# A change to a kernel

A Trainium2 kernel in raw Bass. Each change is traced through the code before it is run; then its result is given, and at the end why.

## The inputs

From the reference program:

~~~python
D_MODEL = 1024
BATCH = 1
SEQ = 1024
DEPTH = 1
DEC_BATCH = 8
DEC_SEQ = 4
PAST_LEN = 2048
PAGE_SIZE = 128
NORM_EPS = 1e-6
SSD_D_INNER = D_MODEL
SSD_HEAD_DIM = 64
SSD_N_HEADS = SSD_D_INNER // SSD_HEAD_DIM
SSD_N_GROUPS = 4
SSD_D_STATE = 128
SSD_CONV = 4
SSD_CHUNK = 128
SSD_CONV_DIM = SSD_D_INNER + 2 * SSD_N_GROUPS * SSD_D_STATE
ATT_WINDOWS = (128, 512, 2048)
ATT_DILATIONS = (1, 4, 16)
ATT_N_GROUPS = 3
ATT_HEADS = 8
ATT_HEAD_DIM = 64
ATT_WIDTH = ATT_HEADS * ATT_HEAD_DIM
ROPE_DIM = ATT_HEAD_DIM // 4
ROPE_THETA = 500000.0
MEM_LEN = 256
MEM_HEADS = 4
MEM_HEAD_DIM = 128
MEM_WIDTH = MEM_HEADS * MEM_HEAD_DIM
N_BRANCHES = 3
IN_SIZES = (SSD_D_INNER, SSD_CONV_DIM, SSD_N_HEADS, ATT_N_GROUPS * 3 * ATT_WIDTH, ATT_WIDTH, MEM_WIDTH, MEM_WIDTH, N_BRANCHES * D_MODEL)
D_IN_PROJ = sum(IN_SIZES)
NEG_INF = -1e30
kernel_name = 'hybrid_ssd_dilated_attn_decoder_step'
~~~

The reference program's inputs, by name, type and shape:

~~~text
x_prompt: float32 [1, 1024, 1024]
x_sample: float32 [8, 4, 1024]
mem_prompt: float32 [1, 256, 1024]
cache_win128_kv: float32 [8, 128, 2, 8, 64]
cache_win512_kv: float32 [8, 512, 2, 8, 64]
cache_win2048_kv: float32 [8, 2048, 2, 8, 64]
cache_mem_kv: float32 [8, 256, 2, 4, 128]
state_conv: float32 [8, 3, 2048]
state_ssm: float32 [8, 16, 64, 128]
norm_in_w: float32 [1024]
w_in: float32 [1024, 12304]
conv_w: float32 [4, 2048]
conv_b: float32 [2048]
dt_bias: float32 [16]
a_log: float32 [16]
d_skip: float32 [16]
ssd_norm_w: float32 [1024]
mem_norm_w: float32 [1024]
w_mem_kv: float32 [1024, 1024]
w_br_ssd: float32 [1024, 1024]
w_br_att: float32 [512, 1024]
w_br_mem: float32 [512, 1024]
w_out: float32 [1024, 1024]
norm_f_w: float32 [1024]
~~~

## The kernel

This version passes the check below. Parts that the changes do not touch are left out, as marked.

~~~python
from contextlib import ExitStack
import numpy as np
import concourse.bass as bass
from concourse import mybir
F32 = mybir.dt.float32
F32R = mybir.dt.float32r
ALU = mybir.AluOpType
ACT = mybir.ActivationFunctionType
AX = mybir.AxisListType.X
P = 128
D = 1024
KT8 = D // P
SEQ = 1024
NB = SEQ // P
BS, TS = 8, 4
NS = BS * TS
TOK = SEQ + NS
MEM = 256
HEADS, HD = 8, 64
AW = HEADS * HD
MH, MD = 4, 128
GROUPS = ((128, 1), (512, 4), (2048, 16))
NG = len(GROUPS)
SH, SP, SG, SN = 16, 64, 4, 128
CONV = 4
CD = D + 2 * SG * SN
C_Z, C_XBC, C_DT = 0, D, D + CD
C_QKV = C_DT + SH
C_ZATT = C_QKV + NG * 3 * AW
C_QMEM = C_ZATT + AW
C_ZMEM = C_QMEM + MH * MD
C_GATE = C_ZMEM + MH * MD
EPS = 1e-6
CW = 256
THIRD = TOK // 3
OROW = AW + 2 * HEADS
HROW = OROW // 2
HH = HEADS // 2
NFT = 48
FT_XBC, FT_GATE, FT_QMEM, FT_ZMEM = 0, 16, 40, 44
def constants():
    i = np.arange(P)
    ident = (i[:, None] == i[None, :]).astype(np.float32)
    neg = np.float32(-1e30)
    prev = np.where(i[None, :] >= i[:, None], np.float32(0), neg)
    diag = np.where(i[None, :] <= i[:, None], np.float32(0), neg)
    same = (i[:, None] % 2) == (i[None, :] % 2)
    two = np.where(same & (i[None, :] <= i[:, None]), np.float32(0), neg)
    upper = (i[:, None] <= i[None, :]).astype(np.float32)
    pos = np.zeros((P, 3 * NB + 1), np.int64)
    for b in range(NB):
        pos[:, b] = P * b + i
        pos[:, NB + b] = b // 2 + 4 * (P * (b % 2) + i)
        pos[:, 2 * NB + b] = 8 * i + b
    pos[:, 3 * NB] = 2048 + i % TS
    inv = np.power(np.float32(500000.0), -np.arange(8, dtype=np.float32) * np.float32(2.0) / np.float32(16))
    ang = pos.astype(np.float32)[:, :, None] * inv[None, None, :].astype(np.float32)
    cos, sin = np.cos(ang).astype(np.float32), np.sin(ang).astype(np.float32)
    rope = np.concatenate([cos, cos, -sin, sin], -1).reshape(P, -1)
    s = np.arange(P)
    upper_s = ((s[:, None] // TS == s[None, :] // TS) & (s[:, None] <= s[None, :])).astype(np.float32)[:, :NS]
    same_b = (s[:, None] // TS == np.arange(BS)[None, :]).astype(np.float32)
    same_s = (s[:, None] // TS == np.arange(NS)[None, :] // TS).astype(np.float32)
    ones = np.ones((P, P), np.float32)
    t_of = (i // HEADS) % TS
    old = np.where(i[None, :] >= t_of[:, None], np.float32(0), neg)
    new = []
    for half in range(2):
        b_of = 4 * half + i // 32
        kb, kt = np.arange(NS) // TS, np.arange(NS) % TS
        mine = kb[None, :] == b_of[:, None]
        new.append(np.where(mine & (kt[None, :] <= t_of[:, None]), np.float32(0), neg))
        new.append(np.where(mine & (kt[None, :] == t_of[:, None]), np.float32(0), neg))
    eq = lambda x, n: (x[:, None] == np.arange(n)[None, :]).astype(np.float32)
    r32 = i % 32
    live = (r32 < TS * MH)[:, None]
    head_att, tok_att = eq(i % HEADS, HEADS), eq(i // HEADS, NS // 2)
    head_mem, tok_mem = eq(r32 % MH, MH) * live, eq(TS * (i // 32) + r32 // MH, NS // 2) * live
    parts = dict(ident=ident, prev=prev, diag=diag, two=two, upper=upper, rope=rope, upper_s=upper_s,
                 same_b=same_b, same_s=same_s, ones=ones, old=old, new=np.concatenate(new, 1),
                 head_att=head_att, tok_att=tok_att, head_mem=head_mem, tok_mem=tok_mem)
    at, offset = {}, 0
    for name, a in parts.items():
        at[name] = (offset, offset + a.shape[1])
        offset += a.shape[1]
    return np.ascontiguousarray(np.concatenate(list(parts.values()), 1), dtype=np.float32), at
CONST, CONST_AT = constants()
NCONST = CONST.shape[1]
NAMES = ['x_prompt', 'x_sample', 'mem_prompt', 'cache_win128_kv', 'cache_win512_kv', 'cache_win2048_kv',
         'cache_mem_kv', 'state_conv', 'state_ssm', 'norm_in_w', 'w_in', 'conv_w', 'conv_b', 'dt_bias', 'a_log',
         'd_skip', 'ssd_norm_w', 'mem_norm_w', 'w_mem_kv', 'w_br_ssd', 'w_br_att', 'w_br_mem', 'w_out', 'norm_f_w']
N_MEM_FILL, N_TAIL_FILL, N_SAMPLE_FILL = 8, 2, 9
PASSES = ((1, 4),)
PASS_AT = {1: 0}
def plan():
    chunks, sched = [], []
    def chunk(kind, detail, src, col):
        chunks.append((kind, detail, src, col))
        return len(chunks) - 1
# ... lines 100 to 121 left out
    def unit(*u):
        units.append(u)
        return len(units) - 1
    def beside(todo, fillers):
        steps = []
        for n in fillers:
            steps += [[s] for s in project(n) + [("split", n)]]
        return around(todo, steps)
    def heads_steps(qkv):
        steps, waiting = [], []
        for n in qkv:
            kind = chunks[n][0]
            for t in range(NB + 1):
                now = [waiting.pop(0)] if len(waiting) >= 3 or (kind == "v" and waiting) else []
                steps.append(now + [("tok", n, t)])
                if kind != "v" and t < NB:
                    waiting.append(("turn", n, t))
            steps.append([("split", n)])
        return steps
    def around(todo, steps):
        groups = []
        for i in range(len(todo) + 1):
            cur, old = todo[i:i + 1], todo[i - 1:i] if i else []
            groups.append([("scores", a) for a in cur] + [("ptrans", a) for a in old])
            groups.append([("softmax", a) for a in cur])
            groups.append([("pv", a) for a in old])
        return spread(groups, steps)
    def spread(groups, steps):
        out, done = [], 0
        for i, g in enumerate(groups):
            out += g
            upto = len(steps) * (i + 1) // len(groups)
            for step in steps[done:upto]:
                out += step
            done = upto
        return out
# ... lines 158 to 173 left out
    def take(k):
        got = []
        for _ in range(k):
            if fill_src:
                got.append(chunk(*fill_src.pop(0)))
        return got
# ... lines 180 to 195 left out
    def gate_steps(k):
        steps = []
        for n in take(k):
            steps += [[s] for s in project(n) + [("split", n)]]
        return steps
# ... lines 201 to 266 left out
def build_program(nc, io, outs):
# ... lines 268 to 326 left out
    def half_free(g, h):
        return n_mem if g == 0 else first_att[g - 1, h] + NB
# ... lines 329 to 337 left out
    def place_of(u, k):
        return (k - sum(u >= at for at in perm_at.values()) % 2) % KT8
    with ExitStack() as ctx:
        def sem(name):
            return ctx.enter_context(nc.semaphore(name))
        def sb(stack, name, shape, dt=F32):
            return stack.enter_context(nc.sbuf_tensor(name, shape, dt))
        def dram(name, shape):
            return nc.dram_tensor(name, shape, F32, kind="Internal").ap()
# ... lines 347 to 349 left out
        qkv_s = dram("qkv_sample", [2, NS, NG * 3 * AW])
        orow = [dram(f"o_rows{g}", [SEQ, OROW]) for g in range(NG)]
        yT = dram("y_T", [16, P, TOK])
        tailT = dram("tail_T", [16, P, 35])
        accT = dram("acc_T", [KT8, P, TOK])
        bank = [ctx.enter_context(nc.psum_tensor(f"bank{i}", [P, 512], F32)) for i in range(8)]
        con = sb(ctx, "con", [P, NCONST])
        def table(name):
            a, b = CONST_AT[name]
            return con[:, a:b]
        w_raw = sb(ctx, "w_raw", [P, KT8, CW])
        w_hi = sb(ctx, "w_hi", [P, 2, KT8, CW], F32R)
        w_lo = sb(ctx, "w_lo", [P, 2, KT8, CW], F32R)
        small = sb(ctx, "small", [P, 64])
        dtv = sb(ctx, "dtv", [P, 9 * SH])
        hrow = sb(ctx, "hrow", [P, 3, SH])
        stage = ExitStack()
# ... lines 367 to 379 left out
        stage = ExitStack()
# ... lines 381 to 388 left out
        stage = ExitStack()
        yBh = sb(stage, "y_s_hi", [P, KT8, TOK], F32R)
        stage.close()
        stage = ExitStack()
        orows = sb(stage, "orows", [P, NB + 1, D])
        stage.close()
        stage = ExitStack()
# ... lines 396 to 401 left out
        area = ExitStack()
# ... lines 403 to 410 left out
        area = ExitStack()
# ... lines 412 to 416 left out
        area = ExitStack()
        QT = sb(area, "QT", [P, 4, SEQ])
        KTt = sb(area, "KT", [P, 4, SEQ])
        V = sb(area, "V", [P, NB, AW])
        area.close()
        area = ExitStack()
# ... lines 423 to 429 left out
        NRING = 6
        area = ExitStack()
# ... lines 432 to 449 left out
        area = ExitStack()
# ... lines 451 to 453 left out
        yy = sb(area, "yy", [P, D])
        yo = sb(area, "yo", [P, D])
        yst = sb(area, "yst", [P, KT8, P])
        skip = sb(area, "skip", [P, D])
        ssdw = sb(area, "ssdw", [P, D])
        sc = sb(area, "sc", [P, 10, 9 * SH])
        yraw = sb(area, "yraw", [P, TOK])
        yst2 = sb(area, "yst2", [P, KT8, NS])
        yoT = sb(area, "yoT", [P, KT8, NS])
        area.close()
        area = ExitStack()
        yBl = sb(area, "y_s_lo", [P, KT8, TOK], F32R)
        gate2 = sb(area, "gate2", [P, TOK])
        acc2 = sb(area, "acc2", [P, TOK])
        yraw2 = sb(area, "yraw2", [P, TOK])
        acc1 = sb(area, "acc1", [P, TOK])
        area.close()
        area = ExitStack()
# ... lines 472 to 530 left out
        def wsrc(n):
            _, _, src, col = chunks[n]
            if src == "att+mem":
                halves = [io["w_br_att"][:, col:col + CW], io["w_br_mem"][:, col:col + CW]]
            else:
                halves = [io[src][512 * i:512 * i + 512, col:col + CW] for i in range(2)]
            return [a.rearrange("(k p) n -> p k n", p=P) for a in halves]
        def token_cols(buf, k, g, b):
            if g == 2 and PASSES[PASS_AT.get(2, 0)][1] == 4:
                lo = 2 * P * (b % 4) + b // 4
                return buf[:, k, lo:lo + 2 * P - 1:2]
            return buf[:, k, P * b:P * b + P]
        def kv_rows(g, b, kv, c0, n):
            out = outs[2 + g].rearrange("a t s h d -> (a t) s (h d)")[:, kv, c0:c0 + n]
            if g == 0:
                return [(0, P, out)] if b == NB - 1 else []
            if g == 1:
                return [(0, P, out.rearrange("(i r) c -> r i c", r=4)[b // 2])] if b % 2 else []
            return [(0, P, out.rearrange("(i r) c -> r i c", r=8)[b])]
        def perm_pairs(i, buf, spare):
            at = range(KT8) if i % 2 == 0 else range(KT8 - 1, -1, -1)
            steps = [(buf[:, a, :], buf[:, b, :].bitcast(F32)) for a, b in zip(at, at[1:])]
            return steps + [(buf[:, at[-1], :], spare)]
        def perm_from(i):
            return 0 if i % 2 == 0 else KT8 - 1
        def perm_out(i, dst):
            old, new = PASSES[i]
            if old == 4 and new == 8:
                return dst[:, 0:SEQ].rearrange("p (e r n) -> p r e n", e=2, r=4)
            return dst[:, 0:SEQ].rearrange("p (r n) -> p r n", r=new if old == 1 else SEQ // old)
        def perm_in(i, src):
            old, new = PASSES[i]
            if old == 4 and new == 8:
                return src[:, 0:SEQ].rearrange("p (r n e) -> p r e n", e=2, r=4)
            return src[:, 0:SEQ].rearrange("p (n r) -> p r n", r=new if old == 1 else SEQ // old)
# ... lines 566 to 578 left out
        def feat_done_stores(k):
            return 16 * (k // 2)
        n_qz = 2 * MH
        def qz_stored(eng):
            for j in range(2):
                eng.wait_ge(s_fst[j], 16 * n_qz // 2)
        def kept(ft):
            return qmem[:, ft - FT_QMEM, :] if ft < FT_ZMEM else zmem[:, ft - FT_ZMEM, :]
        def norm_src(i):
            if i < 2:
                return io["mem_prompt"].rearrange("a (n p) d -> (a n) p d", p=P)[i], P
            if i < 10:
                return io["x_prompt"].rearrange("a (n p) d -> (a n) p d", p=P)[i - 2], P
            return io["x_sample"].rearrange("b t d -> (b t) d"), NS
        def norm_dst(i, hi, q):
            ks = slice(4 * q, 4 * q + 4)
            if i < 2:
                return (memTh if hi else memTl)[:, ks, P * i:P * i + P]
            n = P if i < 10 else NS
            return (hTh if hi else hTl)[:, ks, P * (i - 2):P * (i - 2) + n]
        def keys(a):
            u = units[a]
            if u[0] == "mem":
                return 2, None, 0
            _, g, b, _ = u
            if g == 2:
                return 1, "two", b
            if b == 0 or (g == 1 and b % 2 == 0):
                return 1, "diag", b
            return 2, "prev", b - 1
# ... lines 609 to 677 left out
        s_par = sem("s_par")
# ... lines 679 to 681 left out
        s_s0 = sem("s_s0")
# ... lines 683 to 749 left out
        def keys_evicted(eng, v):
            if on_act[v]:
                eng.wait_ge(s_skA, sum(on_act[:v + 1]))
            else:
                eng.wait_ge(s_skD, v + 1 - sum(on_act[:v + 1]))
        dt_cols = fraw_a[0:SH, 3:3 + TOK]
        def fraw_of(c):
            return fraw_a if c % 2 == 0 else fraw_b
        def kv_loads(i):
            return 16 * len(range(i, 2 * len(sets), NRING))
        def odiag(j):
            return turned_rows[:, AW * j:AW * j + AW]
        def prev_slot(b):
            return yst[:, :, :] if b % 2 else xflat[:, D:2 * D].rearrange("p (i n) -> p i n", i=8)
        def btb(b):
            return (Lflat if b % 2 == 0 else xflat)[0:NS, 512:1024]
        def sprev(b):
            return state if b % 2 == 0 else xdt
        def snew(b):
            return (Lflat[:, D:2 * D] if b % 2 == 0 else yo[:, :]).rearrange("p (i n) -> p i n", i=8)
        def ya_slot(k):
            return (yraw, acc1, acc0)[k % 3][:, :]
        def acc_of(ft):
            return (acc0, acc1)[ft % 2]
# ... lines 774 to 782 left out
        def yb_slot(k):
            return (yraw2, gate2, acc2)[k % 3][:, :]
        def yst_of(c):
            return yst if c < NB else yst2
        def Lm_of(c, q):
            if c < NB:
                return Lm[:, 4 * q:4 * q + 4, :]
            return Lflat[0:NS, P * q:P * q + P].rearrange("p (h n) -> p h n", h=4)
        def D_of(c, q):
            m = P if c < NB else NS
            return bank[3 + q % 2][0:m, 0:4 * m].rearrange("p (h n) -> p h n", h=4)
# ... lines 794 to 797 left out
        def wait_row_stores(eng, s):
            for i in range(4):
                eng.wait_ge(s_row[i], 16 * stored_before[slots_before[s]][i])
            for i in range(2):
                eng.wait_ge(s_ost[i], 16 * o_stores_before[-1][i])
        def wait_part1_stores(eng):
            eng.wait_ge(s_vst, 16 * v_stores_total)
            for i in range(4):
                eng.wait_ge(s_row[i], 16 * stored_before[-1][i])
            for i in range(2):
                eng.wait_ge(s_fst[i], feat_done_stores(stored_feats["sout", 2] - 2 + 1 - i))
                eng.wait_ge(s_ost[i], 16 * o_stores_before[-1][i])
            for i in range(2):
                eng.wait_ge(s_tail[i], 16 * 16)
        def gates_stored(eng):
            for i in range(2):
                eng.wait_ge(s_fst[i], 16 * ((len(feat_no) - i + 1) // 2))
        def merge_free(eng):
            eng.wait_ge(s_pv, len(units))
        def late_free(eng):
            eng.wait_ge(s_sost, 32 * (NG + 1))
            eng.wait_ge(s_sv, len(sets))
        def last_free(eng):
            eng.wait_ge(s_tls, 16 * 9)
            for i in range(2):
                eng.wait_ge(s_est[i], 16 * BS // 2)
        block = ctx.enter_context(nc.Block())
        @block.sync
        def _(sp):
            def load_prev(b):
                src = io["state_ssm"][b].rearrange("h p n -> (h p) n").rearrange("(i q) n -> q i n", q=P)
                sp.dma_start(prev_slot(b), src).then_inc(s_eld[b % 2], 16)
            def load_gate(ft, br):
                sp.dma_start(gate1[:, br, :], featT[FT_GATE + 8 * (br + 1) + ft]).then_inc(s_g1[br], 16)
            for s in sched:
                if s[0] == "norm_a":
# ... lines 834 to 837 left out
                    sp.dma_start(xin[0:n, i % 2, :], src).then_inc(s_x[i % 2], 16)
                    if i == 0:
                        sp.dma_start(normw[:, 0, :], io["mem_norm_w"].partition_broadcast(P)).then_inc(s_const, 16)
                        sp.dma_start(con[:, 0:P], io["const"][:, 0:P]).then_inc(s_const, 16)
                    if i == 2:
                        sp.dma_start(wdt_raw[:, :, :], io["w_in"][:, C_DT:C_DT + SH].rearrange("(k p) n -> p k n", p=P)).then_inc(s_par, 16)
                        sp.dma_start(con[:, P:], io["const"][:, P:]).then_inc(s_par, 16)
                elif s[0] in ("split0", "split"):
                    n = s[1] if s[0] == "split0" else s[1] + 2
                    if n >= n_chunks:
                        continue
                    if n >= 1:
                        sp.wait_ge(s_wlo, n)
                    for i, src in enumerate(wsrc(n)):
                        sp.dma_start(w_raw[:, 4 * i:4 * i + 4, :], src).then_inc(s_w, 16)
                    if n == 0:
                        sp.dma_start(normw[:, 1, :], io["norm_in_w"].partition_broadcast(P)).then_inc(s_par, 16)
                elif s[0] == "merge":
                    b = s[1]
# ... lines 857 to 906 left out
                elif s[0] == "ssd_setup":
                    late_free(sp)
                    sp.dma_start(ssdw[:, :], io["ssd_norm_w"].partition_broadcast(P)).then_inc(s_par, 16)
                elif s[0] == "yal":
                    k = s[1]
# ... lines 912 to 974 left out
                elif s[0] == "out":
                    _, n, t = s
                    x = out_no[s]
                    if x == 4:
                        sp.wait_ge(s_ml, 3 * KT8)
                        sp.dma_start(normf[:, :], io["norm_f_w"].partition_broadcast(P)).then_inc(s_par, 16)
                    if x >= 4:
                        sp.wait_ge(s_pjv, first_out + x - 3)
# ... lines 983 to 987 left out
        def _(pool):
            pool.dma_start(hrow[:, 0, :], io["dt_bias"].partition_broadcast(P)).then_inc(s_cv, 16)
            pool.dma_start(hrow[:, 1, :], io["a_log"].partition_broadcast(P)).then_inc(s_cv, 16)
            pool.dma_start(hrow[:, 2, :], io["d_skip"].partition_broadcast(P)).then_inc(s_cv, 16)
            pool.dma_start(obuf[0:64, 0, 0:P], io["conv_w"].rearrange("k (f p) -> (k f) p", p=P)).then_inc(s_cv, 16)
            pool.dma_start(obuf[64:80, 0, 0:P], io["conv_b"].rearrange("(f p) -> f p", p=P)).then_inc(s_cv, 16)
# ... lines 994 to 996 left out
            for s in sched:
# ... lines 998 to 1094 left out
                elif s[0] == "ssd" and s[2] == 0:
# ... lines 1096 to 1103 left out
                    nc.gpsimd.tensor_tensor(skip[0:m, :].rearrange("p (h d) -> p h d", h=SH), xtok[0:m, :].rearrange("p (h d) -> p h d", h=SH),
                                            hrow[0:m, 2, :].unsqueeze(2).broadcast_to([m, SH, SP]), ALU.mult).then_inc(s_pool, 1)
                elif s[0] == "ssd" and s[2] == 3 and s[1] < NB:
                    c = s[1]
                    pool.wait_ge(s_do, c + 1)
                    pool.wait_ge(s_s0, 4)
                    if c:
                        pool.wait_ge(s_dsn, 2 * c)
# ... lines 1112 to 1149 left out
        def _(act):
            nchain = [0]
            def link(ins):
                nchain[0] += 1
                ins.then_inc(s_act, 1)
                act.wait_ge(s_act, nchain[0])
            def split_hi(n):
                act.wait_ge(s_w, 32 * (n + 1))
                if n >= 2:
                    act.wait_ge(s_pj, chunk_end[n - 2])
                act.activation(w_hi[:, n % 2, :, :], w_raw[:, :, :], ACT.Copy).then_inc(s_whi, 1)
            for s in sched:
# ... lines 1162 to 1170 left out
                elif s[0] == "norm_b":
# ... lines 1172 to 1174 left out
                    for q in range(2):
                        src = bank[3 + 2 * (i % 2) + q][:, :].rearrange("p (k n) -> p k n", k=4)[:, :, 0:m]
                        act.activation(norm_dst(i, True, q), src, ACT.Copy).then_inc(s_hhi, 1)
                elif s[0] in ("split0", "split"):
                    n = s[1] if s[0] == "split0" else s[1] + 2
                    if n < n_chunks:
                        split_hi(n)
                elif s[0] == "dt_w":
                    act.wait_ge(s_par, 48)
                    act.activation(wdt_hi[:, :, :], wdt_raw[:, :, :], ACT.Copy).then_inc(s_dte, 1)
                elif s[0] == "dt":
                    act.wait_ge(s_dtp, 1)
                    for j in range(3):
                        ins = act.activation(dt_cols[:, THIRD * j:THIRD * j + THIRD], bank[(3, 5, 6)[j]][0:SH, 0:THIRD], ACT.Copy)
                    ins.then_inc(s_dte, 1)
# ... lines 1190 to 1346 left out
                elif s[0] == "ssd_setup":
                    late_free(act)
                    act.wait_ge(s_cv, 16 * 9)
                    act.activation(hrow[:, 1, :], hrow[:, 1, :], ACT.Exp).then_inc(s_s0a, 1)
                    act.wait_ge(s_s0, 1)
                    act.activation(sc[:, 9, :], sc[:, 7, :], ACT.Exp, scale=-1.0).then_inc(s_s0a, 1)
                    act.wait_ge(s_s0, 2)
                    act.activation(sc[:, 4, :], sc[:, 7, :], ACT.Ln).then_inc(s_s0a, 1)
                elif s[0] == "ssd_dA":
                    act.wait_ge(s_s0, 4)
                    for dst, src in ((3, 2), (4, 4), (5, 5)):
                        act.activation(sc[:, dst, 0:P], sc[:, src, 0:P], ACT.Exp)
# ... lines 1359 to 1366 left out
                elif s[0] == "yb":
                    k = s[1]
                    at = k % 3
                    act.wait_ge(s_kv[at], kv_loads(at) + 16 * len(range(at, KT8, 3)) + 16 * (k // 3 + 1))
                    if k == 6:
                        act.wait_ge(s_p1st[0], 16 * KT8 // 2)
                    act.activation(yBh[:, k, :], yb_slot(k), ACT.Copy).then_inc(s_yah, 1)
                elif s[0] == "ssd":
# ... lines 1375 to 1387 left out
                    elif q in (1, 2):
                        for qq in (2 * q - 2, 2 * q - 1):
                            act.wait_ge(s_dD, 4 * c + qq + 1)
                            if qq == 0 and c == 0:
                                act.wait_ge(s_tls, 16 * 9)
# ... lines 1393 to 1400 left out
                            ins.then_inc(s_ddf, 1)
                            act.wait_ge(s_ddf, 4 * c + qq + 1)
                            act.activation(l, l, ACT.Exp, scale=-1.0).then_inc(s_dL, 1)
                    elif q == 5:
                        act.wait_ge(s_dyd, c + 1)
                        act.activation(yo[0:m, :], yy[0:m, :], ACT.Square, accum_out=small[0:m, 32 + c:33 + c]).then_inc(s_sq, 1)
                        act.wait_ge(s_var, n_norm + c + 1)
                        act.activation(small[0:m, 32 + c:33 + c], small[0:m, 32 + c:33 + c], ACT.Sqrt).then_inc(s_rstd, 1)
# ... lines 1409 to 1459 left out
        def _(dve):
            nchain = [0]
            def link(ins):
                nchain[0] += 1
                ins.then_inc(s_dve, 1)
                dve.wait_ge(s_dve, nchain[0])
            def split_lo(n):
                dve.wait_ge(s_whi, n + 1)
                dve.tensor_tensor(w_lo[:, n % 2, :, :], w_raw[:, :, :], w_hi[:, n % 2, :, :].bitcast(F32),
                                  ALU.subtract).then_inc(s_wlo, 1)
            where = [(g, tok) for _, g, tok in key_prod.values()]
            def sum_heads(x):
                g, tok = where[x]
                dve.wait_ge(s_km, x + 1)
                dve.tensor_reduce(sT[:, g, 8 * tok:8 * tok + 8], prod[:, x % 2, :].rearrange("p (h d) -> p h d", h=HEADS),
                                  AX, ALU.add).then_inc(s_kr, 1)
            link(dve.memset(fraw_a[:, 0:3], 0.0))
            link(dve.memset(dtv[:, P:], 0.0))
            dve.wait_ge(s_const, 32)
            for s in sched:
                if s[0] == "norm_a":
                    i = s[1]
                    m = P if i < 10 else NS
                    if i == 2:
                        dve.wait_ge(s_par, 48)
                    r = small[0:m, i:i + 1]
                    dve.wait_ge(s_sq, i + 1)
                    link(dve.tensor_scalar(r, r, 1.0 / D, EPS, ALU.mult, ALU.add))
                    dve.reciprocal(r, r).then_inc(s_var, 1)
                    dve.wait_ge(s_rstd, i + 1)
                    x = xin[0:m, i % 2, :]
                    dve.scalar_tensor_tensor(x, x, r, normw[0:m, 0 if i < 2 else 1, :], ALU.mult, ALU.mult).then_inc(s_xn, 1)
                elif s[0] == "norm_b":
                    i = s[1]
                    m = P if i < 10 else NS
                    for q in range(2):
                        dve.wait_ge(s_hhi, 2 * i + q + 1)
                        src = bank[3 + 2 * (i % 2) + q][:, :].rearrange("p (k n) -> p k n", k=4)[:, :, 0:m]
                        if i == 10:
                            dve.tensor_tensor(hTw[:, 4 * q:4 * q + 4, TOK:], src, norm_dst(i, True, q).bitcast(F32), ALU.subtract)
                        dve.tensor_tensor(norm_dst(i, False, q), src, norm_dst(i, True, q).bitcast(F32), ALU.subtract).then_inc(s_hlo, 1)
                elif s[0] in ("split0", "low"):
                    n = s[1] if s[0] == "split0" else s[1] + 2
# ... lines 1503 to 1581 left out
                elif s[0] == "scores":
# ... lines 1583 to 1589 left out
                    for j in range(2):
                        src = bank[3 + j][:, :].rearrange("p (h n) -> p h n", h=2)[:, :, 0:w]
                        dst = soft[:, slot, j::2, 0:w]
                        if mask is None:
                            ins = dve.tensor_copy(dst, src)
                        else:
                            c0 = CONST_AT[mask][0]
                            ins = dve.tensor_tensor(dst, src, con[:, c0:c0 + w].unsqueeze(1).broadcast_to([P, 2, w]), ALU.add)
                        ins.then_inc(s_msk if j else s_msk3, 1)
                elif s[0] == "softmax":
                    a = s[1]
                    u = units[a]
                    w = keys(a)[0] * P
                    slot = a % 2
# ... lines 1604 to 1617 left out
                    if u[0] == "mem":
                        dve.wait_ge(s_exp, a + 1)
                        link(dve.reciprocal(mstat[:, slot, 8:12], mstat[:, slot, 0:4]))
                        dve.tensor_tensor(soft[:, slot, :, :], soft[:, slot, :, :],
                                          mstat[:, slot, 8:12].unsqueeze(2).broadcast_to([P, 4, CW]), ALU.mult).then_inc(s_pn, 1)
                elif s[0] == "ptrans":
                    a = s[1]
# ... lines 1625 to 1646 left out
                elif s[0] == "merge":
# ... lines 1648 to 1660 left out
                    link(dve.tensor_tensor(fh(mm), fh(mm), top[:, 2], ALU.max))
                    dve.tensor_tensor(gfh(mw[:, 0:24]), top, fh(mm).unsqueeze(1).broadcast_to([P, NG, 2, HH]), ALU.subtract).then_inc(s_mgm, 1)
                    dve.wait_ge(s_mgx, b + 1)
                    link(dve.tensor_tensor(gfh(mw[:, 64:88]), tot, gfh(mw[:, 32:56]), ALU.mult))
# ... lines 1665 to 1782 left out
                elif s[0] == "ssd_setup":
# ... lines 1784 to 1789 left out
                    link(dve.tensor_scalar(sc[:, 7, :], sc[:, 8, :], -1.0, None, ALU.mult))
                    dve.tensor_tensor(sc[:, 7, :], sc[:, 7, :], sc[:, 8, :], ALU.max).then_inc(s_s0, 1)
                    dve.wait_ge(s_s0a, 2)
                    dve.tensor_scalar(sc[:, 7, :], sc[:, 9, :], 1.0, None, ALU.add).then_inc(s_s0, 1)
                    dve.wait_ge(s_s0, 2)
                    link(dve.tensor_scalar(sc[:, 5, :], sc[:, 7, :], -1.0, None, ALU.add))
                    link(dve.tensor_tensor(sc[:, 5, :], sc[:, 9, :], sc[:, 5, :], ALU.subtract))
# ... lines 1797 to 1799 left out
                    link(dve.tensor_tensor(sc[:, 5, :], sc[:, 5, :], sc[:, 4, :], ALU.add))
                    link(dve.scalar_tensor_tensor(sc[:, 0, :], sc[:, 8, :], 0.0, sc[:, 5, :], ALU.max, ALU.add))
                    link(dve.tensor_tensor(v3(1), v3(0), bc(1), ALU.mult))
                    link(dve.tensor_scalar(sc[:, 1, :], sc[:, 1, :], -1.0, None, ALU.mult))
                    link(dve.tensor_copy(yo[0:NS, :].rearrange("p (h d) -> p h d", h=SH),
                                         sc[0:NS, 1, P:].unsqueeze(2).broadcast_to([NS, SH, SP])))
                    dve.memset(state[:, :], 0.0).then_inc(s_s0, 1)
                elif s[0] == "ssd_dA":
                    dve.wait_ge(s_ft, 1)
                    dve.tensor_copy(sc[:, 2, 0:P], bank[6][:, 0:P])
                    dve.tensor_copy(sc[0:NS, 2, P:], bank[6][0:NS, P:144])
                    dve.tensor_copy(sc[:, 5, 0:P], bank[6][:, 256:384])
                    dve.tensor_copy(sc[0:NS, 5, P:], bank[6][0:NS, 384:400])
                    link(dve.tensor_copy(cdraw, bank[7][:, 0:64]))
                    dve.tensor_tensor(sc[:, 4, 0:P], sc[:, 5, 0:P], sc[:, 2, 0:P], ALU.subtract)
                    dve.tensor_tensor(sc[0:NS, 4, P:], sc[0:NS, 5, P:], sc[0:NS, 2, P:], ALU.subtract).then_inc(s_s0, 1)
                    dve.wait_ge(s_s0a, 4)
                    dve.tensor_tensor(sc[:, 6, 0:P], sc[:, 0, 0:P], sc[:, 4, 0:P], ALU.mult)
                    link(dve.tensor_tensor(sc[0:NS, 6, P:], sc[0:NS, 0, P:], sc[0:NS, 4, P:], ALU.mult))
                elif s[0] == "ya":
                    k = s[1]
                    dve.wait_ge(s_yah, k + 1)
                    dve.tensor_tensor(yAl[:, k, :], ya_slot(k), yAh[:, k, :].bitcast(F32), ALU.subtract).then_inc(s_yal, 1)
                elif s[0] == "yb":
                    k = s[1]
                    dve.wait_ge(s_yah, KT8 + k + 1)
# ... lines 1826 to 1866 left out
                elif s[0] == "ssd":
# ... lines 1868 to 1872 left out
                    if q == 0:
# ... lines 1874 to 1877 left out
                        dve.tensor_tensor(CBm[0:m, :, 0:m], bank[6][0:m, 0:4 * m].rearrange("p (g n) -> p g n", g=SG),
                                          up.unsqueeze(1).broadcast_to([m, SG, m]), ALU.mult).then_inc(s_dcb, 1)
                        dve.wait_ge(s_dxt, c + 1)
                        if c >= 1:
# ... lines 1882 to 1888 left out
                    elif q in (1, 2):
                        for qq in (2 * q - 2, 2 * q - 1):
                            dve.wait_ge(s_dL, 4 * c + qq + 1)
                            if qq == 0:
                                dve.wait_ge(s_dcb, c + 1)
                            l = Lm_of(c, qq)
                            dve.tensor_tensor(l, l, CBm[0:m, qq, 0:m].unsqueeze(1).broadcast_to([m, 4, m]), ALU.mult).then_inc(s_dM, 1)
                    elif q == 3 and c == NB:
                        dve.wait_ge(s_dy, c + 1)
# ... lines 1898 to 1902 left out
                        dve.wait_ge(s_fst8, 16)
                        dve.tensor_scalar(btb(0), btok[0:NS, :], table("same_b")[0:NS, 0:1], None, ALU.mult).then_inc(s_eb, 1)
                    elif q == 4:
                        if c < NB:
# ... lines 1907 to 1925 left out
                        def next_state(i):
                            if i == 0:
                                dve.wait_ge(s_pool, 2 * c + 2)
                            dve.wait_ge(s_ds, 2 * c + i + 1)
                            dve.tensor_tensor(state[:, 512 * i:512 * i + 512], state[:, 512 * i:512 * i + 512],
                                              bank[6][:, :], ALU.add).then_inc(s_dsn, 1)
# ... lines 1932 to 1938 left out
                        dve.wait_ge(s_zt, 16 * (c + 1))
                        dve.tensor_tensor(yy[0:m, :], yy[0:m, :], zt[0:m, :], ALU.mult).then_inc(s_dyd, 1)
                        dve.wait_ge(s_dyd, c + 1)
                    elif q == 5:
                        r = small[0:m, 32 + c:33 + c]
                        dve.wait_ge(s_sq, n_norm + c + 1)
                        link(dve.tensor_scalar(r, r, 1.0 / D, EPS, ALU.mult, ALU.add))
                        dve.reciprocal(r, r).then_inc(s_var, 1)
                        dve.wait_ge(s_rstd, n_norm + c + 1)
                        if c == 0:
                            dve.wait_ge(s_par, 64)
                        dve.scalar_tensor_tensor(yy[0:m, :], yy[0:m, :], r, ssdw[0:m, :], ALU.mult, ALU.mult).then_inc(s_xn, 1)
                elif s[0] == "ssd_sd":
                    b = s[1]
                    if b + 1 < BS:
                        if b >= 1:
                            dve.wait_ge(s_es, b)
                        dve.tensor_scalar(btb(b + 1), btok[0:NS, :], table("same_b")[0:NS, b + 1:b + 2], None, ALU.mult).then_inc(s_eb, 1)
                    dve.wait_ge(s_es, b + 1)
                    if b >= 2:
# ... lines 1959 to 1963 left out
                elif s[0] == "out":
# ... lines 1965 to 1969 left out
                    c0 = CW * chunks[n][1]
                    dve.tensor_tensor(orows[0:m, t, c0:c0 + CW], bank[u % 3][0:m, 0:CW], xres[0:m, x % 4, :], ALU.add).then_inc(s_pjv, 1)
                    if chunks[n][1] == 3:
                        r = small[0:m, 44 + t:45 + t]
                        dve.wait_ge(s_sq, n_norm + NB + 1 + t + 1)
                        link(dve.tensor_scalar(r, r, 1.0 / D, EPS, ALU.mult, ALU.add))
                        dve.reciprocal(r, r).then_inc(s_var, 1)
                        dve.wait_ge(s_rstd, n_norm + NB + 1 + t + 1)
                        dve.wait_ge(s_par, 80)
                        dve.scalar_tensor_tensor(orows[0:m, t, :], orows[0:m, t, :], r, normf[0:m, :], ALU.mult, ALU.mult).then_inc(s_xn, 1)
        @block.tensor
        def _(pe):
            ident = table("ident")
            pe.wait_ge(s_const, 32)
            def bank_free(u):
                if u >= 3:
                    pe.wait_ge(s_pjev, u - 2)
            def three(out, xh, xl, wh, wl, nk, signal=None):
                for k in range(nk):
                    pe.matmul(out, xh(k), wh(k), start=(k == 0), stop=False)
                    pe.matmul(out, xh(k), wl(k), start=False, stop=False)
                    ins = pe.matmul(out, xl(k), wh(k), start=False, stop=(k == nk - 1))
                return ins
            def perm_done(i):
                pe.wait_ge(s_prmh, KT8 * (i + 1))
                pe.wait_ge(s_prml, KT8 * (i + 1))
            def sample_off(b):
                pe.wait_ge(s_ec, b + 1)
                for i in range(8):
                    ins = pe.matmul(bank[7][:, NS * i + TS * b:NS * i + TS * b + TS], sprev(b)[:, P * i:P * i + P],
                                    xcs[:, 12 + i // 2, TS * b:TS * b + TS], start=True, stop=True)
                ins.then_inc(s_eo, 1)
            started = set()
            for s in sched:
# ... lines 2004 to 2015 left out
                elif s[0] == "dt":
                    pe.wait_ge(s_hlo, 2 * n_norm)
                    pe.wait_ge(s_cv, 16 * 9)
                    pe.transpose(bank[7][:, 0:80], obuf[0:80, 0, 0:P], ident[0:80, 0:80]).then_inc(s_cvt, 1)
                    for f in range(16):
                        src = softT[0:24, f // 8, 2 * (f // 4 % 2):2 * (f // 4 % 2) + 2, :, :].rearrange("p a b n -> p (a b) n")[:, f % 4, :]
# ... lines 2022 to 2191 left out
                elif s[0] == "skey" and s[1] in key_prod:
# ... lines 2193 to 2198 left out
                    pe.matmul(bank[3 + x % 4][:, :], unit_r[:, tok:tok + 1].broadcast_to([2 * NS, P]), qS[:, g - 1, :],
                              start=True, stop=True).then_inc(s_qb, 1)
                elif s[0] == "skey":
                    n = s[1]
# ... lines 2203 to 2283 left out
                elif s[0] == "ssd_dA":
                    pe.wait_ge(s_s0, 3)
                    pe.wait_ge(s_tle, 4)
                    pe.wait_ge(s_so, 1)
                    dA = sc[:, 1, :]
                    pe.matmul(bank[6][:, 0:P], table("upper"), dA[:, 0:P], start=True, stop=True)
                    pe.matmul(bank[6][0:NS, P:144], table("upper_s")[0:NS, :], dA[0:NS, P:], start=True, stop=True)
                    pe.matmul(bank[6][:, 256:384], table("ones"), dA[:, 0:P], start=True, stop=True)
                    pe.matmul(bank[6][0:NS, 384:400], table("same_s")[0:NS, :], dA[0:NS, P:], start=True, stop=True)
                    for i in range(8):
                        ins = pe.matmul(bank[7][:, 8 * i:8 * i + 8], yo[0:NS, P * i:P * i + P], table("same_b")[0:NS, :], start=True, stop=True)
                    ins.then_inc(s_ft, 1)
                elif s[0] in ("p1", "p2", "out"):
                    n = s[1]
                    slot = n % 2
                    u = proj[s]
# ... lines 2300 to 2328 left out
                elif s[0] == "ssd":
                    _, c, q = s
                    m = P if c < NB else NS
                    h0 = SH * c
                    x = xc if c < NB else xcs
                    if q == 0:
                        pe.wait_ge(s_xc, 16 * (c + 1))
                        if c == 0:
                            pe.wait_ge(s_s0, 4)
                        else:
                            pe.wait_ge(s_dyp, c)
                            pe.wait_ge(s_dsn, 2 * min(c, NB))
                            if c == NB:
                                pe.wait_ge(s_fs, 2)
                                pe.wait_ge(s_dys, NB)
# ... lines 2344 to 2346 left out
                        for f in range(4):
                            pe.transpose(bank[5][0:m, P * f:P * f + P], x[:, 8 + f, 0:m], ident)
                        for g in range(SG):
                            ins = pe.matmul(bank[6][0:m, m * g:m * g + m], x[:, 8 + g, 0:m], x[:, 12 + g, 0:m], start=True, stop=True)
                        ins.then_inc(s_db, 1)
                    elif q in (1, 2):
                        up = (table("upper") if c < NB else table("upper_s"))[0:m, 0:m]
                        for qq in (2 * q - 2, 2 * q - 1):
                            if qq == 0:
                                pe.wait_ge(s_dxt, c + 1)
                            if qq >= 2:
                                pe.wait_ge(s_ddf, 4 * c + qq - 1)
                            for h in range(4):
                                col = h0 + 4 * qq + h
                                ins = pe.matmul(D_of(c, qq)[:, h, :], sc[0:m, 1, col:col + 1].broadcast_to([m, m]), up, start=True, stop=True)
                            ins.then_inc(s_dD, 1)
                    elif q == 3:
                        pe.wait_ge(s_dxd, c + 1)
                        pe.wait_ge(s_dbt, c + 1)
                        def state_part(i):
                            if i == 0:
                                pe.wait_ge(s_dcb, c + 1)
                            else:
                                pe.wait_ge(s_dsn, 2 * c + 1)
                            for g in (2 * i, 2 * i + 1):
                                ins = pe.matmul(bank[6][:, 256 * (g % 2):256 * (g % 2) + 256], btok[:, P * g:P * g + P],
                                                xdec[:, 256 * g:256 * g + 256], start=True, stop=True)
                            ins.then_inc(s_ds, 1)
# ... lines 2375 to 2441 left out
OUTS = [(1, SEQ, D), (BS, TS, D), (1, 128, 2, HEADS, HD), (1, 512, 2, HEADS, HD), (1, SEQ, 2, HEADS, HD),
        (1, MEM, 2, MH, MD), (1, CONV - 1, CD), (1, SH, SP, SN), (BS, TS, 2, HEADS, HD), (BS, TS, 2, HEADS, HD),
        (BS, TS, 2, HEADS, HD), (BS, CONV - 1, CD), (BS, SH, SP, SN)]
def kernel(**inputs):
    import concourse.bacc as bacc
    from concourse.bass_utils import run_bass_kernel_spmd
    nc = bacc.Bacc("TRN2", target_bir_lowering=False, num_devices=1)
    arrays = {f"in_{name}": np.ascontiguousarray(inputs[name]) for name in NAMES}
    arrays["in_const"] = CONST
    io = {name[3:]: nc.dram_tensor(name, a.shape, mybir.dt.from_np(a.dtype), kind="ExternalInput").ap()
          for name, a in arrays.items()}
    outs = [nc.dram_tensor(f"out_{i}", shape, F32, kind="ExternalOutput").ap() for i, shape in enumerate(OUTS)]
    build_program(nc, io, outs)
    r = run_bass_kernel_spmd(nc, [arrays], core_ids=[0])
    return tuple(r.results[0][f"out_{i}"] for i in range(len(OUTS)))
~~~

## The check

Each version is built for the chip and then run in the instruction-level simulator with its race detector on. The run must end, and the outputs must be finite and agree with the reference within bounds. A version can fail by a data race, a semaphore race, a deadlock, NaN or inf, wrong values, a read of memory that it has not written, or a refusal by the build. The simulator fills memory that was never written with NaN and refuses most reads of bytes that still belong to an earlier tile. The race detector takes semaphore waits and drains, with what follows from them, as order. Queue order serves between TensorE's matmuls and transposes, except in the row-tile case below; on another engine it does not order a compute instruction's write after an earlier compute instruction's read, whatever the distance. It also counts as data races, when nothing orders them, two engines on one PSUM bank and 32-partition quadrant, reads included; two matmuls from different row tiles of one tiling mode into one bank and quadrant; and two Pool instructions in which different Q7 cores both read or both write the same 16 partitions, the cores being counted from each operand's start partition. A wait on an engine's compute instruction covers its earlier compute instructions. Most reads of SBUF or PSUM bytes last written under another tensor's name are refused, padding included.

## Change 1, to the kernel above

~~~diff
--- before.py
+++ after.py
@@ -76,7 +76,9 @@
     live = (r32 < TS * MH)[:, None]
     head_att, tok_att = eq(i % HEADS, HEADS), eq(i // HEADS, NS // 2)
     head_mem, tok_mem = eq(r32 % MH, MH) * live, eq(TS * (i // 32) + r32 // MH, NS // 2) * live
-    parts = dict(ident=ident, prev=prev, diag=diag, two=two, upper=upper, rope=rope, upper_s=upper_s,
+    twice = eq(i % SH, SH)
+    pick = np.stack([np.where(i % 32 < SH, 1.0, -1.0), np.where(i % 32 < SH, 0.0, 1.0)], 1).astype(np.float32)
+    parts = dict(ident=ident, twice=twice, pick=pick, prev=prev, diag=diag, two=two, upper=upper, rope=rope, upper_s=upper_s,
                  same_b=same_b, same_s=same_s, ones=ones, old=old, new=np.concatenate(new, 1),
                  head_att=head_att, tok_att=tok_att, head_mem=head_mem, tok_mem=tok_mem)
     at, offset = {}, 0
@@ -460,6 +462,8 @@
         yraw = sb(area, "yraw", [P, TOK])
         yst2 = sb(area, "yst2", [P, KT8, NS])
         yoT = sb(area, "yoT", [P, KT8, NS])
+        acsT = sb(area, "acsT", [2 * SH, TOK], F32R)
+        head_r = sb(area, "head_r", [2 * SH, SH], F32R)
         area.close()
         area = ExitStack()
         yBl = sb(area, "y_s_lo", [P, KT8, TOK], F32R)
@@ -1816,6 +1820,14 @@
                     dve.wait_ge(s_s0a, 4)
                     dve.tensor_tensor(sc[:, 6, 0:P], sc[:, 0, 0:P], sc[:, 4, 0:P], ALU.mult)
                     link(dve.tensor_tensor(sc[0:NS, 6, P:], sc[0:NS, 0, P:], sc[0:NS, 4, P:], ALU.mult))
+                    pick = table("pick")[0:2 * SH]
+                    raw = yo[0:2 * SH, :]
+                    for j, (c0, n) in enumerate(((0, 512), (512, 512), (SEQ, NS))):
+                        part, at = bank[3 + j][0:2 * SH, 0:n], acsT[:, c0:c0 + n]
+                        link(dve.tensor_copy(at, part))
+                        link(dve.tensor_scalar(raw[:, 0:n], part, pick[:, 1:2], None, ALU.mult))
+                        link(dve.scalar_tensor_tensor(at, at.bitcast(F32), pick[:, 0:1], raw[:, 0:n], ALU.mult, ALU.add))
+                    dve.tensor_copy(head_r[:, :], table("twice")[0:2 * SH, :]).then_inc(s_s0, 1)
                 elif s[0] == "ya":
                     k = s[1]
                     dve.wait_ge(s_yah, k + 1)
@@ -2290,6 +2302,10 @@
                     pe.matmul(bank[6][0:NS, P:144], table("upper_s")[0:NS, :], dA[0:NS, P:], start=True, stop=True)
                     pe.matmul(bank[6][:, 256:384], table("ones"), dA[:, 0:P], start=True, stop=True)
                     pe.matmul(bank[6][0:NS, 384:400], table("same_s")[0:NS, :], dA[0:NS, P:], start=True, stop=True)
+                    for c in range(NB + 1):
+                        m, up = (P, table("upper")) if c < NB else (NS, table("upper_s")[0:NS, :])
+                        twice = dA[0:m, SH * c:SH * c + SH].unsqueeze(1).broadcast_to([m, 2, SH])
+                        pe.matmul(bank[3 + c // 4][0:2 * SH, P * (c % 4):P * (c % 4) + m], twice, up, start=True, stop=True)
                     for i in range(8):
                         ins = pe.matmul(bank[7][:, 8 * i:8 * i + 8], yo[0:NS, P * i:P * i + P], table("same_b")[0:NS, :], start=True, stop=True)
                     ins.then_inc(s_ft, 1)
@@ -2350,15 +2366,16 @@
                             ins = pe.matmul(bank[6][0:m, m * g:m * g + m], x[:, 8 + g, 0:m], x[:, 12 + g, 0:m], start=True, stop=True)
                         ins.then_inc(s_db, 1)
                     elif q in (1, 2):
-                        up = (table("upper") if c < NB else table("upper_s"))[0:m, 0:m]
                         for qq in (2 * q - 2, 2 * q - 1):
                             if qq == 0:
                                 pe.wait_ge(s_dxt, c + 1)
                             if qq >= 2:
                                 pe.wait_ge(s_ddf, 4 * c + qq - 1)
+                            if c == 0 and qq == 0:
+                                pe.wait_ge(s_s0, 5)
                             for h in range(4):
-                                col = h0 + 4 * qq + h
-                                ins = pe.matmul(D_of(c, qq)[:, h, :], sc[0:m, 1, col:col + 1].broadcast_to([m, m]), up, start=True, stop=True)
+                                head = head_r[:, 4 * qq + h:4 * qq + h + 1].broadcast_to([2 * SH, m])
+                                ins = pe.matmul(D_of(c, qq)[:, h, :], head, acsT[:, P * c:P * c + m], start=True, stop=True)
                             ins.then_inc(s_dD, 1)
                     elif q == 3:
                         pe.wait_ge(s_dxd, c + 1)
~~~

### Trace

1. The hunks in order.
 - constants(): `twice` [128,16] and `pick` [128,2] go in after `ident`, and later offsets move by 18.
 - Area: `acsT` [32,1056] and `head_r` [32,16], both F32R, after `yoT`.
 - DVE `ssd_dA`: three rounds read banks 3, 4, 5, use `yo` rows 0..31 as scratch and write `acsT`. Then `head_r` is written with one more `s_s0` increment.
 - PE `ssd_dA`: nine matmuls into banks 3, 4, 5, before the bank 7 group and its `s_ft`.
 - PE `ssd` q 1 and 2: `up` and `col` go, a wait `s_s0 >= 5` comes at c=0, qq=0, and the operands become `head_r` and `acsT`.

2. Constants. `ident` stays at columns 0..127, so `con[:, 0:P]` under `s_const` still loads it. `twice` is at 128..143 and `pick` at 144..145, inside the `con[:, P:]` load. Masks go through `CONST_AT`, so they follow the shift. DVE passed `s_par >= 48` at norm i=2, long before `ssd_dA`. The new names are written before they are read.

3. Arithmetic of the split. Rows 0..15 of `pick` are (1, 0) and rows 16..31 are (-1, 1). The stationary operand `[m, 2, SH]` gives out row 16d+h = the prefix sum of head h, for d = 0 and 1. Round j first writes the rounded value to `at`, then raw = part * pick1, then at = at * pick0 + raw. Rows 0..15 become hi, and rows 16..31 become part - hi, the low part. Column 4qq+h of `head_r` has ones at rows 4qq+h and 16+4qq+h. Every output partition therefore gets hi + lo of the prefix sum, as the old product with `up` did. For c=8, m=32, columns 1024..1055 of `acsT` are used, filled by j=2. The values hold.

4. Shapes and legality. c=0..3 go to bank 3 at columns 0, 128, 256, 384; c=4..7 go to bank 4 likewise; c=8 goes to bank 5, columns 0..31. Each fits a 2 KiB bank. The DVE rounds take 512, 512 and 32 columns. `raw[:, 0:n]` needs at most 512 of 1024 columns. Each DVE instruction has one PSUM tensor input at most; the third has two SBUF tensors, both starting at partition 0. The matmul in q 1 and 2 has F32R on both sides, written by F32R-output instructions. The single-column broadcast has the form of `unit_r`. K is 32 from partition 0, which is the first row tile.

5. Is `yo` still being read when `raw` overwrites it? PE reads `yo[0:NS, ...]` in the bank 7 group, whose last matmul increments `s_ft`. DVE passed `s_ft >= 1` at the top of the step. The overwrite is ordered. In-round DVE dependences go through `link`, which increments and waits each time.

6. Are banks 3, 4, 5 free when PE writes them in `ssd_dA`? PE waits `s_s0 >= 3`, which comes from the DVE memset at the end of setup. DVE had by then waited `s_s0a >= 2`, an ACT instruction of setup. A wait on an engine's compute instruction covers its earlier compute instructions, so the DVE and ACT readers scheduled before setup are done. `s_tle` and `s_so` are waited too. The entry to these banks looks closed, as far as the printed lines go.

7. Count of `s_s0`. The printed setup gives 1, 2, 3; the subtraction in `ssd_dA` gives 4; `head_r` gives 5. All are from DVE. Pool and ACT wait for 4, and that value keeps its meaning. It now fires before the new DVE rounds, not after them.

8. Do the new DVE reads of the banks finish before PE reuses them? The DVE order is: `s_s0` reaches 4; wait `s_s0a >= 4`; two products; j=0 reads bank 3 twice; j=1 reads bank 4 twice; j=2 reads bank 5 twice; `head_r`, value 5. PE at `ssd` c=0, q=0 waits only
 `pe.wait_ge(s_xc, 16 * (c + 1))` and `pe.wait_ge(s_s0, 4)`, in the printed lines. Then it runs `pe.transpose(bank[5][0:m, P * f:P * f + P], x[:, 8 + f, 0:m], ident)`. For f=0 that writes bank 5, partitions 0..127, columns 0..127.

9. Does another wait order that pair? `s_xc` has DMA increments in steps of 16 and its wait count says that inputs arrived; nothing printed ties it to the later DVE rounds. The `s_s0 >= 5` wait stands in q 1, behind the q 0 transposes in the PE stream, so it cannot protect them. The three lines 2344 to 2346 are left out; the `s_dxt` protocol suggests the x transposes into banks 3 and 4 there. The schedule between `ssd_dA` and the first `ssd` is left out too; a `p1` placed there could make PE wait on `s_yal`, which DVE raises after the rounds. Nothing printed shows that, and q 0 itself does not rely on it.

10. Consequence. While DVE is still in round 0 or 1, PE can overwrite bank 5 columns 0..31, which round 2 has yet to read as prefix sums of chunk 8. Even a different column would count, since the Trainium skill's PSUM page says that two engines on one bank and quadrant at once collide. A semaphore at 4 says nothing about instructions DVE issues after that increment.

11. Remaining places. D matmuls for c=0 onward follow `s_s0 >= 5`, so `acsT` and `head_r` are ready. `acsT` adds 4224 bytes and `head_r` 64; the area total cannot be formed from the printed lines, nor its overlap with `acc1` of the next area, which `ya_slot` uses early. The nine matmuls precede the group that signals `s_ft`, so DVE sees them complete.

12. Weighing. Values, shapes and the `s_s0` count hold. The fault to be met first is the pair in step 8: the DVE reads of bank 5 (and probably 3 and 4) against PE transposes gated by the old value 4. A data race is the forecast, with the unseen schedule as the main doubt.

Verdict before the run: it fails with a data race (chance of passing: 16 in 100).

### Result

The version was refused by the build.

~~~text
AssertionError: matmul: the stationary operand (lhsT) lowers to [[1440, 128], [0, 2], [1, 16]], which must be a [K, M] pattern with exactly one free dimension (got 3 dims including the partition dim); slice or rearrange lhsT so its free dims merge (the compiler back end: "RHS AP can only have one free dimension")
  line 2471, in kernel: build_program(nc, io, outs)
  line 1992, in build_program: @block.tensor
  line 2308, in _: pe.matmul(bank[3 + c // 4][0:2 * SH, P * (c % 4):P * (c % 4) + m], twice, up, start=True, stop=True)
~~~

## Trying a fix

The message says that the stationary operand lowers to [[1440, 128], [0, 2], [1, 16]], while lhsT may have only one free dimension. In it 1440 is the row of `sc`, 10 * 144, and 128 is `m` for c = 0. The change's `.unsqueeze(1).broadcast_to([m, 2, SH])` makes a step-0 dimension of 2 before a step-1 dimension of 16, and the two cannot merge. A repair can supply 32 adjacent columns per chunk that already hold the heads twice. Planes 2 and 3 of `sc` are 288 adjacent columns, exactly 9 * 32, and in the printed lines they are first filled after `s_ft`, so DVE can put the doubled copy there in `ssd_setup` without new space. The broadcasts of `head_r` keep one free dimension. Step 8's unordered bank reuse also stands, so the q 0 wait must count to 5.

~~~diff
--- before.py
+++ after.py
@@ -1806,4 +1806,7 @@
                     link(dve.tensor_tensor(v3(1), v3(0), bc(1), ALU.mult))
                     link(dve.tensor_scalar(sc[:, 1, :], sc[:, 1, :], -1.0, None, ALU.mult))
+                    doubled = sc[:, 2:4, :].rearrange("p a n -> p (a n)").rearrange("p (c d h) -> p c d h", d=2, h=SH)
+                    for d in range(2):
+                        link(dve.tensor_copy(doubled[:, :, d, :], sc[:, 1, :].rearrange("p (c h) -> p c h", h=SH)))
                     link(dve.tensor_copy(yo[0:NS, :].rearrange("p (h d) -> p h d", h=SH),
                                          sc[0:NS, 1, P:].unsqueeze(2).broadcast_to([NS, SH, SP])))
@@ -2305,5 +2308,5 @@
                     for c in range(NB + 1):
                         m, up = (P, table("upper")) if c < NB else (NS, table("upper_s")[0:NS, :])
-                        twice = dA[0:m, SH * c:SH * c + SH].unsqueeze(1).broadcast_to([m, 2, SH])
+                        twice = sc[0:m, 2:4, :].rearrange("p a n -> p (a n)")[:, 2 * SH * c:2 * SH * c + 2 * SH]
                         pe.matmul(bank[3 + c // 4][0:2 * SH, P * (c % 4):P * (c % 4) + m], twice, up, start=True, stop=True)
                     for i in range(8):
@@ -2351,5 +2354,5 @@
                         pe.wait_ge(s_xc, 16 * (c + 1))
                         if c == 0:
-                            pe.wait_ge(s_s0, 4)
+                            pe.wait_ge(s_s0, 5)
                         else:
                             pe.wait_ge(s_dyp, c)
~~~

Each stationary operand is now one run of 32 columns. The copies end before `s_s0` reaches 3, which PE awaits, and planes 2 and 3 are overwritten only after `s_ft` or `s_s0 >= 4`. The wait for 5 puts all new bank reads before the q 0 transposes, and DVE needs nothing from PE there. The remaining risks are `acsT` lying over bytes that another area still uses, such as `acc1`, and left-out users of banks 3 to 5. Passing is somewhat likelier than not. Chance of passing: 66 in 100.

The patched version failed with a data race.

~~~text
RaceCondition: Single-core race (core 0)
READ(acsT) without proper synchronization with prior op WRITE(acc1) that updates s_kv1 to 496, but this READ only waited on s_kv1 >= 480. The prior op is SDMA packets on HWDGE queue of SP (qSPDynamicHW) engines 0,1,2,3,4,5,6,7,8,9,10,11,12,13,14,15 (#364 on engine 0).
Prior Instruction I-690 :  SP DMACopy out=[dt.float32@acc1_set:[[1056, 128], [1, 1056]]] in=[dt.float32@y_T_set+1216512:[[1056, 128], [1, 1056]]] queue=qSPDynamicHW mode=Copy oob_is_err=True cce_op=AluOpType.bypass single_packet=False ant_dge_precooked=True  update:S[s_kv1]+=16
Current Instruction I-21310 :  PE Matmult wait:S[s_dxt]>=7 out=[dt.float32@bank3_set:[[512, 128], [1, 128]]] in=[dt.float32r@acsT_set+768:[[1056, 32], [1, 128]], dt.float32r@head_r_set:[[16, 32], [0, 128]]] start_tensor_calc=True stop_tensor_calc=True tile_size=(32, 128) tile_position=(0, 0) 
~~~

### A second try, on top of the first

The first fault is gone: every matmul builds and the run is well inside the scan. The new fault is one that it hid, and step 11 had left it open. PE reads `acsT` from column 768, 6 * 128, so chunk 6, while the SP DMA that raises `s_kv1` to 496 writes `acc1`; PE's order covers only 480. The DMA reads y_T at 1216512, 9 * 128 * 1056, which is `yT[9]`, a likely load for `ya_slot`. The change put `acsT` after `yoT`, where `acc1` of the next area lies. `acsT` needs 4224 bytes clear of `acc1`. `yraw` has that size and is a slot beside `acc1`, so `acsT` takes its place, and `yraw` moves onto the `rope`, `old` and `new` tables, 800 + 128 + 128 = 1056 columns, likely dead by then. `head_r` goes beside `hrow`, paid for by building it from `ident`.

~~~diff
--- before.py
+++ after.py
@@ -77,8 +77,7 @@
     head_att, tok_att = eq(i % HEADS, HEADS), eq(i // HEADS, NS // 2)
     head_mem, tok_mem = eq(r32 % MH, MH) * live, eq(TS * (i // 32) + r32 // MH, NS // 2) * live
-    twice = eq(i % SH, SH)
     pick = np.stack([np.where(i % 32 < SH, 1.0, -1.0), np.where(i % 32 < SH, 0.0, 1.0)], 1).astype(np.float32)
-    parts = dict(ident=ident, twice=twice, pick=pick, prev=prev, diag=diag, two=two, upper=upper, rope=rope, upper_s=upper_s,
-                 same_b=same_b, same_s=same_s, ones=ones, old=old, new=np.concatenate(new, 1),
+    parts = dict(ident=ident, pick=pick, prev=prev, diag=diag, two=two, upper=upper, upper_s=upper_s,
+                 same_b=same_b, same_s=same_s, ones=ones, rope=rope, old=old, new=np.concatenate(new, 1),
                  head_att=head_att, tok_att=tok_att, head_mem=head_mem, tok_mem=tok_mem)
     at, offset = {}, 0
@@ -366,4 +365,5 @@
         dtv = sb(ctx, "dtv", [P, 9 * SH])
         hrow = sb(ctx, "hrow", [P, 3, SH])
+        head_r = sb(ctx, "head_r", [2 * SH, SH], F32R)
         stage = ExitStack()
         rows = sb(stage, "rows", [P, 4, CW])
@@ -460,9 +460,8 @@
         ssdw = sb(area, "ssdw", [P, D])
         sc = sb(area, "sc", [P, 10, 9 * SH])
-        yraw = sb(area, "yraw", [P, TOK])
+        acsT = sb(area, "acsT", [2 * SH, TOK], F32R)
+        yraw = con[:, CONST_AT["rope"][0]:CONST_AT["rope"][0] + TOK]
         yst2 = sb(area, "yst2", [P, KT8, NS])
         yoT = sb(area, "yoT", [P, KT8, NS])
-        acsT = sb(area, "acsT", [2 * SH, TOK], F32R)
-        head_r = sb(area, "head_r", [2 * SH, SH], F32R)
         area.close()
         area = ExitStack()
@@ -1831,5 +1830,6 @@
                         link(dve.tensor_scalar(raw[:, 0:n], part, pick[:, 1:2], None, ALU.mult))
                         link(dve.scalar_tensor_tensor(at, at.bitcast(F32), pick[:, 0:1], raw[:, 0:n], ALU.mult, ALU.add))
-                    dve.tensor_copy(head_r[:, :], table("twice")[0:2 * SH, :]).then_inc(s_s0, 1)
+                    eye = table("ident")[0:2 * SH]
+                    dve.tensor_tensor(head_r[:, :], eye[:, 0:SH], eye[:, SH:2 * SH], ALU.add).then_inc(s_s0, 1)
                 elif s[0] == "ya":
                     k = s[1]
~~~

`yst2` and `yoT` keep their places in the area, `acsT` cannot meet `acc1`, and dropping the 16 `twice` columns pays for the 64 bytes of `head_r`. The risks rest on left-out lines: a `yraw` load issued before the last rope or sample-mask read, a late user of those tables, another tensor still in use over the old `yraw` bytes when `ssd_dA` writes `acsT`, or a value bound. Passing is slightly more likely than failing. Chance of passing: 57 in 100.

The patched version passed the check.

The run bears out both cures together: the doubled copy builds, and `acsT` no longer meets `acc1`. It was not run on a chip. The q 0 wait for 5 passed but was never tested alone, and it leaves the q 1 wait for 5 redundant. The patch gives up the `twice` table, and `rope`, `old` and `new` once `yraw` is loaded. The printed lines do not show that they are dead by then, nor that the load goes to `ya_slot`; both were guesses, and the passing run met no late reader of those tables.

## Why change 1 failed

The build's own message states the first rule: a stationary operand is a [K, M] pattern with one free dimension. Two free dims of more than one element each merge only if the outer step equals the inner step times the inner count. Here that is 1 * 16, and the repeat has step 0. Before the change the operand was one column of `sc` broadcast to `[m, m]`, a single free dim.

The second rule is the check's: two accesses to the same bytes, one of them a write and at least one of them by a compute instruction, need an order from waits or drains, with what follows from them, or, outside the row-tile case, from queue order between TensorE's matmuls and transposes, whatever names the tensors carry. `area.close()` lets the next area take the same space again. A tensor appended to the end of an area can therefore reach bytes that a later area's tensor uses while the first area is still live. Before the change no `acsT` stood there, so the early load of `acc1` did not meet these reads of the scan.

On a chip. The build refuses this version, so no program exists and nothing reaches a chip.

The trace in hindsight. Step 4 went wrong. Under "Shapes and legality" it checked output widths, PSUM inputs, F32R and the `head_r` broadcast, but never wrote out the pattern of `twice`. Step 3 had even named the operand, "The stationary operand `[m, 2, SH]`", and used it only for arithmetic. Step 12 repeated the error in "Values, shapes and the `s_s0` count hold", and so the verdict named a data race where the build refused the kernel.

Step 11 raised the overlap with `acc1` and rightly said that the printed lines cannot settle it. The second run did: a data race, but on `acsT` and not on the banks that the verdict meant. Step 12 then weighed only the bank race.

The race of steps 8 to 10 was never run, because the first try already raised the q 0 wait to 5. In the printed lines the wait for 4 does leave DVE's reads of bank 5 uncovered before the transpose. Step 9's guess that the x transposes use banks 3 and 4 has only indirect support: PE waits `s_dxt` before it writes D into bank 3, but the transposes themselves are not printed.

To carry over. When a change hands a matmul a new stationary operand built with `unsqueeze` and `broadcast_to`, write out its step and count pairs and check that the free dims merge into one; a repeat of a run longer than one element does not. When it also appends a tensor to an area whose space is used again, check which later tensors reach those bytes while it is live.
